# Earlier split of gated outputs and earlier output-projection partials beside the last mixer job of the A and B layers

A Trainium2 kernel in raw Bass, reviewed for correctness before it was run.

## The reference

~~~python
import math
import jax, jax.numpy as jnp
from jax import lax
import numpy as np
D_MODEL = 1024
BATCH = 1
SEQ = 1024
DEPTH = 4
DEC_BATCH = 1
DEC_SEQ = 32
PAST_LEN = 512
CHUNK = 64
N_MIXERS = 3
Q_BLOCK = 128
EPS = 1e-6
NEG = -1e30
MIX_W = D_MODEL
MEM_TOKENS = 256
MEM_HEADS = 4
MEM_HEAD_DIM = 64
MEM_W = MEM_HEADS * MEM_HEAD_DIM
BRANCH_W = MIX_W - MEM_W
GATE_W = MIX_W
A_HEADS = 12
A_HEAD_DIM = 64
A_BAND_CHUNKS = 8
A_PAST_ROWS = A_BAND_CHUNKS * CHUNK
A_REL_CLIP = 128
B_HEADS = 6
B_HEAD_DIM = 64
B_V_DIM = 2 * B_HEAD_DIM
C_HEADS = 12
C_NOPE = 64
C_ROPE = 32
C_V = 64
C_Q_LORA = 384
C_KV_LORA = 256
ROPE_BASE = 10000.0
N_A = (DEPTH + 2) // 3
N_B = (DEPTH + 1) // 3
N_C = DEPTH // 3
IN_A = 3 * A_HEADS * A_HEAD_DIM + MEM_W + GATE_W
IN_B = 2 * B_HEADS * 2 * B_HEAD_DIM + B_HEADS * B_V_DIM + MEM_W + GATE_W
IN_C = C_Q_LORA + C_KV_LORA + C_ROPE + MEM_W + GATE_W
kernel_name = "hybrid_chunk_stream_encoder_step"
def _rmsnorm(x, g):
    xf = x.astype(jnp.float32)
    y = xf * lax.rsqrt(jnp.mean(xf * xf, axis=-1, keepdims=True) + EPS)
    return (y * g.astype(jnp.float32)).astype(x.dtype)
def _past_pos(rows):
    return PAST_LEN - rows + jnp.arange(rows)
def _chunk_mask(q_pos, k_pos):
    return (k_pos[None, :] // CHUNK) <= (q_pos[:, None] // CHUNK)
def _sweep_queries(fn, q_pos, *qs):
    T = q_pos.shape[0]
    nb = T // Q_BLOCK
    to_blocks = lambda a: jnp.moveaxis(a.reshape((a.shape[0], nb, Q_BLOCK) + a.shape[2:]), 1, 0)
    out = lax.map(lambda args: fn(*args), (q_pos.reshape(nb, Q_BLOCK),) + tuple(to_blocks(a) for a in qs))
    out = jnp.moveaxis(out, 0, 1)
    return out.reshape((out.shape[0], T) + out.shape[3:])
def _rope(x, pos):
    d = x.shape[-1]
    half = d // 2
    inv = jnp.exp(-math.log(ROPE_BASE) * jnp.arange(half, dtype=jnp.float32) * 2.0 / d)
    ang = pos.astype(jnp.float32)[:, None] * inv[None, :]
    ang = ang.reshape((1, ang.shape[0]) + (1,) * (x.ndim - 3) + (half,))
    cos, sin = jnp.cos(ang), jnp.sin(ang)
    x1 = x[..., :half].astype(jnp.float32)
    x2 = x[..., half:].astype(jnp.float32)
    return jnp.concatenate([x1 * cos - x2 * sin, x2 * cos + x1 * sin], axis=-1).astype(x.dtype)
def _band_attend(q, k, v, q_pos, k_pos, rel_bias):
    s = jnp.einsum('bqhd,bkhd->bhqk', q, k, preferred_element_type=jnp.float32) * (A_HEAD_DIM ** -0.5)
    rel = jnp.clip(q_pos[:, None] - k_pos[None, :], -A_REL_CLIP, A_REL_CLIP) + A_REL_CLIP
    bias = jnp.moveaxis(rel_bias[rel], -1, 0).astype(jnp.float32)
    qc = q_pos[:, None] // CHUNK
    kc = k_pos[None, :] // CHUNK
    valid = (k_pos[None, :] >= 0) & (kc <= qc) & (kc >= qc - A_BAND_CHUNKS)
    p = jax.nn.softmax(jnp.where(valid, s + bias, NEG), axis=-1)
    return jnp.einsum('bhqk,bkhd->bqhd', p, v.astype(jnp.float32))
def _mixer_a(u, pos, rel_bias, past):
    B, T, _ = u.shape
    hd = A_HEADS * A_HEAD_DIM
    q, k, v = (u[..., n * hd:(n + 1) * hd].reshape(B, T, A_HEADS, A_HEAD_DIM) for n in range(3))
    if past is None:
        nc = T // CHUNK
        band = A_PAST_ROWS + CHUNK
        pad = ((0, 0), (A_PAST_ROWS, 0), (0, 0), (0, 0))
        kp, vp = jnp.pad(k, pad), jnp.pad(v, pad)
        qc = jnp.moveaxis(q.reshape(B, nc, CHUNK, A_HEADS, A_HEAD_DIM), 1, 0)
        def one_chunk(args):
            c, qb = args
            start = c * CHUNK
            kb = lax.dynamic_slice_in_dim(kp, start, band, axis=1)
            vb = lax.dynamic_slice_in_dim(vp, start, band, axis=1)
            q_pos = start + jnp.arange(CHUNK)
            k_pos = start - A_PAST_ROWS + jnp.arange(band)
            return _band_attend(qb, kb, vb, q_pos, k_pos, rel_bias)
        o = lax.map(one_chunk, (jnp.arange(nc), qc))
        o = jnp.moveaxis(o, 0, 1).reshape(B, T, hd)
        keep = min(A_PAST_ROWS, T)
        new = (k[:, T - keep:], v[:, T - keep:])
    else:
        ck, cv = past
        kk = jnp.concatenate([ck, k], axis=1)
        vv = jnp.concatenate([cv, v], axis=1)
        k_pos = jnp.concatenate([_past_pos(ck.shape[1]), pos])
        o = _band_attend(q, kk, vv, pos, k_pos, rel_bias).reshape(B, T, hd)
        new = (k, v)
    return o.astype(u.dtype), new
def _mixer_b(u, pos, lam_p, sub_g, lam_init, past):
    B, T, _ = u.shape
    qk_w = B_HEADS * 2 * B_HEAD_DIM
    q = u[..., :qk_w].reshape(B, T, B_HEADS, 2, B_HEAD_DIM)
    k = u[..., qk_w:2 * qk_w].reshape(B, T, B_HEADS, 2, B_HEAD_DIM)
    v = u[..., 2 * qk_w:].reshape(B, T, B_HEADS, B_V_DIM)
    lp = lam_p.astype(jnp.float32)
    lam = jnp.exp(jnp.sum(lp[0] * lp[1])) - jnp.exp(jnp.sum(lp[2] * lp[3])) + lam_init
    slopes = jnp.exp2(-8.0 * jnp.arange(1, B_HEADS + 1, dtype=jnp.float32) / B_HEADS)
    if past is None:
        kk, vv, k_pos = k, v, pos
    else:
        ck, cv = past
        kk = jnp.concatenate([ck, k], axis=1)
        vv = jnp.concatenate([cv, v], axis=1)
        k_pos = jnp.concatenate([_past_pos(ck.shape[1]), pos])
    def attend(q_pos, qb):
        s = jnp.einsum('bqhid,bkhid->bihqk', qb, kk, preferred_element_type=jnp.float32) * (B_HEAD_DIM ** -0.5)
        dist = jnp.abs(q_pos[:, None] - k_pos[None, :]).astype(jnp.float32)
        s = jnp.where(_chunk_mask(q_pos, k_pos), s - slopes[:, None, None] * dist[None], NEG)
        p = jax.nn.softmax(s, axis=-1)
        p_diff = p[:, 0] - lam * p[:, 1]
        return jnp.einsum('bhqk,bkhe->bqhe', p_diff, vv.astype(jnp.float32))
    o = _sweep_queries(attend, pos, q) if past is None else attend(pos, q)
    o = _rmsnorm(o, sub_g) * (1.0 - lam_init)
    return o.reshape(B, T, B_HEADS * B_V_DIM).astype(u.dtype), (k, v)
def _mixer_c(u, pos, q_norm_g, kv_norm_g, w_uq, w_ukv, past):
    B, T, _ = u.shape
    cq = u[..., :C_Q_LORA]
    ckv = u[..., C_Q_LORA:C_Q_LORA + C_KV_LORA]
    kr = u[..., C_Q_LORA + C_KV_LORA:C_Q_LORA + C_KV_LORA + C_ROPE]
    q = (_rmsnorm(cq, q_norm_g) @ w_uq).reshape(B, T, C_HEADS, C_NOPE + C_ROPE)
    q_nope, q_rope = q[..., :C_NOPE], _rope(q[..., C_NOPE:], pos)
    lat = _rmsnorm(ckv, kv_norm_g)
    kr = _rope(kr, pos)
    if past is None:
        lat_all, kr_all, k_pos = lat, kr, pos
    else:
        cl, cr = past
        lat_all = jnp.concatenate([cl, lat], axis=1)
        kr_all = jnp.concatenate([cr, kr], axis=1)
        k_pos = jnp.concatenate([_past_pos(cl.shape[1]), pos])
    kv = (lat_all @ w_ukv).reshape(B, lat_all.shape[1], C_HEADS, C_NOPE + C_V)
    k_nope, v = kv[..., :C_NOPE], kv[..., C_NOPE:]
    scale = (C_NOPE + C_ROPE) ** -0.5
    def attend(q_pos, qn, qr):
        s = (jnp.einsum('bqhd,bkhd->bhqk', qn, k_nope, preferred_element_type=jnp.float32)
             + jnp.einsum('bqhd,bkd->bhqk', qr, kr_all, preferred_element_type=jnp.float32)) * scale
        p = jax.nn.softmax(jnp.where(_chunk_mask(q_pos, k_pos), s, NEG), axis=-1)
        return jnp.einsum('bhqk,bkhd->bqhd', p, v.astype(jnp.float32))
    o = _sweep_queries(attend, pos, q_nope, q_rope) if past is None else attend(pos, q_nope, q_rope)
    return o.reshape(B, T, C_HEADS * C_V).astype(u.dtype), (lat, kr)
def _mem_attend(mq, mk, mv):
    s = jnp.einsum('bqhd,bmhd->bhqm', mq, mk, preferred_element_type=jnp.float32) * (MEM_HEAD_DIM ** -0.5)
    p = jax.nn.softmax(s, axis=-1)
    return jnp.einsum('bhqm,bmhd->bqhd', p, mv.astype(jnp.float32))
def _trunk(x, pos, mem_k, mem_v, past, norm_g, final_g, w_out, w_in_a, rel_bias_a, w_in_b, lambda_b,
           subln_g_b, w_in_c, q_norm_g_c, kv_norm_g_c, w_uq_c, w_ukv_c):
    new_a, new_b, new_c = [], [], []
    B, T, _ = x.shape
    for i in range(DEPTH):
        kind, j = i % N_MIXERS, i // N_MIXERS
        h = _rmsnorm(x, norm_g[i])
        u = h @ (w_in_a, w_in_b, w_in_c)[kind][j]
        n_mix = u.shape[-1] - MEM_W - GATE_W
        mix_u, mq, gate = u[..., :n_mix], u[..., n_mix:n_mix + MEM_W], u[..., n_mix + MEM_W:]
        if kind == 0:
            lp = None if past is None else (past[0][j], past[1][j])
            br, st = _mixer_a(mix_u, pos, rel_bias_a[j], lp)
            new_a.append(st)
        elif kind == 1:
            lp = None if past is None else (past[2][j], past[3][j])
            lam_init = 0.8 - 0.6 * math.exp(-0.3 * i)
            br, st = _mixer_b(mix_u, pos, lambda_b[j], subln_g_b[j], lam_init, lp)
            new_b.append(st)
        else:
            lp = None if past is None else (past[4][j], past[5][j])
            br, st = _mixer_c(mix_u, pos, q_norm_g_c[j], kv_norm_g_c[j], w_uq_c[j], w_ukv_c[j], lp)
            new_c.append(st)
        mo = _mem_attend(mq.reshape(B, T, MEM_HEADS, MEM_HEAD_DIM), mem_k[i], mem_v[i]).reshape(B, T, MEM_W)
        y = jnp.concatenate([br.astype(x.dtype), mo.astype(x.dtype)], axis=-1) * jax.nn.silu(gate)
        x = x + y @ w_out[i]
    return _rmsnorm(x, final_g), new_a, new_b, new_c
def setup_inputs(seed: int = 0) -> dict:
    key = jax.random.key(seed)
    ks = jax.random.split(key, 32)
    nrm = lambda k, shape, s: jax.random.normal(k, shape, jnp.float32) * s
    a_rows = min(A_PAST_ROWS, PAST_LEN)
    return {
        "x_prompt": nrm(ks[0], (BATCH, SEQ, D_MODEL), 1.0),
        "x_sample": nrm(ks[1], (DEC_BATCH, DEC_SEQ, D_MODEL), 1.0),
        "cache_a_k": nrm(ks[2], (N_A, DEC_BATCH, a_rows, A_HEADS, A_HEAD_DIM), 1.0),
        "cache_a_v": nrm(ks[3], (N_A, DEC_BATCH, a_rows, A_HEADS, A_HEAD_DIM), 1.0),
        "cache_b_k": nrm(ks[4], (N_B, DEC_BATCH, PAST_LEN, B_HEADS, 2, B_HEAD_DIM), 1.0),
        "cache_b_v": nrm(ks[5], (N_B, DEC_BATCH, PAST_LEN, B_HEADS, B_V_DIM), 1.0),
        "cache_c_lat": nrm(ks[6], (N_C, DEC_BATCH, PAST_LEN, C_KV_LORA), 1.0),
        "cache_c_rope": nrm(ks[7], (N_C, DEC_BATCH, PAST_LEN, C_ROPE), 1.0),
        "cache_mem_k": nrm(ks[8], (DEPTH, DEC_BATCH, MEM_TOKENS, MEM_HEADS, MEM_HEAD_DIM), 1.0),
        "cache_mem_v": nrm(ks[9], (DEPTH, DEC_BATCH, MEM_TOKENS, MEM_HEADS, MEM_HEAD_DIM), 1.0),
        "mem_prompt": nrm(ks[10], (BATCH, MEM_TOKENS, D_MODEL), 1.0),
        "norm_g": 1.0 + nrm(ks[11], (DEPTH, D_MODEL), 0.02),
        "final_g": 1.0 + nrm(ks[12], (D_MODEL,), 0.02),
        "mem_norm_g": 1.0 + nrm(ks[13], (DEPTH, D_MODEL), 0.02),
        "w_mem_kv": nrm(ks[14], (DEPTH, D_MODEL, 2 * MEM_W), D_MODEL ** -0.5),
        "w_out": nrm(ks[15], (DEPTH, MIX_W, D_MODEL), MIX_W ** -0.5),
        "w_in_a": nrm(ks[16], (N_A, D_MODEL, IN_A), D_MODEL ** -0.5),
        "rel_bias_a": nrm(ks[17], (N_A, 2 * A_REL_CLIP + 1, A_HEADS), 0.2),
        "w_in_b": nrm(ks[18], (N_B, D_MODEL, IN_B), D_MODEL ** -0.5),
        "lambda_b": nrm(ks[19], (N_B, 4, B_HEAD_DIM), 0.1),
        "subln_g_b": 1.0 + nrm(ks[20], (N_B, B_V_DIM), 0.02),
        "w_in_c": nrm(ks[21], (N_C, D_MODEL, IN_C), D_MODEL ** -0.5),
        "q_norm_g_c": 1.0 + nrm(ks[22], (N_C, C_Q_LORA), 0.02),
        "kv_norm_g_c": 1.0 + nrm(ks[23], (N_C, C_KV_LORA), 0.02),
        "w_uq_c": nrm(ks[24], (N_C, C_Q_LORA, C_HEADS * (C_NOPE + C_ROPE)), C_Q_LORA ** -0.5),
        "w_ukv_c": nrm(ks[25], (N_C, C_KV_LORA, C_HEADS * (C_NOPE + C_V)), C_KV_LORA ** -0.5),
    }
def reference(x_prompt, x_sample, cache_a_k, cache_a_v, cache_b_k, cache_b_v, cache_c_lat, cache_c_rope,
              cache_mem_k, cache_mem_v, mem_prompt, norm_g, final_g, mem_norm_g, w_mem_kv, w_out, w_in_a,
              rel_bias_a, w_in_b, lambda_b, subln_g_b, w_in_c, q_norm_g_c, kv_norm_g_c, w_uq_c, w_ukv_c):
    Bp = mem_prompt.shape[0]
    mem_k_p, mem_v_p = [], []
    for i in range(DEPTH):
        mkv = _rmsnorm(mem_prompt, mem_norm_g[i]) @ w_mem_kv[i]
        mem_k_p.append(mkv[..., :MEM_W].reshape(Bp, MEM_TOKENS, MEM_HEADS, MEM_HEAD_DIM))
        mem_v_p.append(mkv[..., MEM_W:].reshape(Bp, MEM_TOKENS, MEM_HEADS, MEM_HEAD_DIM))
    weights = (norm_g, final_g, w_out, w_in_a, rel_bias_a, w_in_b, lambda_b, subln_g_b,
               w_in_c, q_norm_g_c, kv_norm_g_c, w_uq_c, w_ukv_c)
    pos_p = jnp.arange(x_prompt.shape[1])
    y_prompt, na_p, nb_p, nc_p = _trunk(x_prompt, pos_p, mem_k_p, mem_v_p, None, *weights)
    pos_s = PAST_LEN + jnp.arange(x_sample.shape[1])
    past = (cache_a_k, cache_a_v, cache_b_k, cache_b_v, cache_c_lat, cache_c_rope)
    y_sample, na_s, nb_s, nc_s = _trunk(x_sample, pos_s, cache_mem_k, cache_mem_v, past, *weights)
    stk = lambda lst, n: jnp.stack([s[n] for s in lst])
    return (y_prompt, y_sample,
            stk(na_p, 0), stk(na_p, 1), stk(na_s, 0), stk(na_s, 1),
            stk(nb_p, 0), stk(nb_p, 1), stk(nb_s, 0), stk(nb_s, 1),
            stk(nc_p, 0), stk(nc_p, 1), stk(nc_s, 0), stk(nc_s, 1),
            jnp.stack(mem_k_p), jnp.stack(mem_v_p))
_drawn_inputs = setup_inputs
def setup_inputs(seed=0):
    import zlib
    import numpy as np
    out = dict(_drawn_inputs(seed))
    spreads = {}
    factors = {'cache_c_rope': 3.151,
     'final_g': 2.891,
     'mem_norm_g': 2.871,
     'rel_bias_a': 4.475,
     'subln_g_b': 8.0,
     'q_norm_g_c': 8.0,
     'kv_norm_g_c': 2.719}
    for name, (base, spread) in spreads.items():
        noise = np.random.default_rng([zlib.crc32(name.encode()), seed]).standard_normal(out[name].shape)
        drawn = base * np.exp(spread * noise) if base else spread * noise
        out[name] = __import__('jax').numpy.asarray(drawn.astype(out[name].dtype))
    for name, factor in factors.items():
        out[name] = (out[name] * factor).astype(out[name].dtype)
    return out
~~~

## The kernel before

This version passed the check below.

Parts that the change does not touch are left out, as marked.

~~~python
import math
from contextlib import ExitStack
import numpy as np
import concourse.bass as bass
from concourse import mybir
F32 = mybir.dt.float32
F32R = mybir.dt.float32r
ALU = mybir.AluOpType
ACT = mybir.ActivationFunctionType
D = 1024
KT = D // 128
SEQ, DEC, PAST = 1024, 32, 512
TOK = SEQ + DEC
KEYS = TOK + PAST
MEMT = 256
CHUNK_TOK = TOK // 3
CHUNK_KEY = KEYS // 4
DEPTH, CHUNK = 4, 64
BAND = 640
EPS = 1e-6
NEG = -1e30
Q_LORA, KV_LORA, ROPE = 384, 256, 32
SCALE_64 = 64.0 ** -0.5
SCALE_C = 96.0 ** -0.5
KINDS = "ABCA"
LAM_INIT = 0.8 - 0.6 * math.exp(-0.3 * 1)
PASSES = ((0, 0), (0, 1), (1, 0))
PV_PASSES = ((0, 0), (1, 0), (0, 1))
G_NORM, G_FINAL, G_MEM, G_SUB, G_Q, G_KV = 0, 32, 40, 72, 73, 76
N_GAINS = 78
PROB = 4928
class Tile:
    def __init__(self, q0, rows, segs, bias0):
        self.q0, self.rows, self.segs, self.bias0 = q0, rows, segs, bias0
        self.width = segs[-1][1] + segs[-1][2]
class Chunk:
    def __init__(self, cells, rects, mults):
        self.cells, self.rects, self.mults = cells, rects, mults
class Unit:
    def __init__(self, job, g, tiles, chunks, q0, qn):
        self.job, self.g, self.tiles, self.chunks = job, g, tiles, chunks
        self.q0, self.qn = q0, qn
        self.size = 2 * sum(t.width for t in tiles)
        self.decoded = g == 4
class Job:
    def __init__(self, n, kind, layer, index, tile):
        self.n, self.kind, self.layer, self.index, self.tile = n, kind, layer, index, tile
        self.v_turned, self.sides = [], {}
        self.units = units_of(self)
class Side:
    def __init__(self, n, weight, k_tiles, what, a, cols, dst, job, chunk, chunks, bank):
        self.n, self.weight, self.k_tiles, self.what = n, weight, k_tiles, what
        self.a, self.cols, self.dst, self.job = a, cols, dst, job
        self.chunk, self.chunks, self.bank = chunk, chunks, bank
        self.before = None
def key_segments(first, count):
    return [(first + a, a, min(512, count - a)) for a in range(0, count, 512)]
def token_chunks(total, size):
    return [(a, min(size, total - a)) for a in range(0, total, size)]
def prompt_tiles(kind, g):
    tiles, spans = [], []
    for t in (2 * g, 2 * g + 1):
        if kind == "M":
            k0, count, bias0 = 0, MEMT, 0
        elif kind == "A":
            k0 = max(0, t - 4)
            count, bias0 = (t + 1 - k0) * 128, 128 * (4 - min(t, 4))
        else:
            k0, count, bias0 = 0, (t + 1) * 128, 128 * (7 - t)
        tiles.append(Tile(128 * t, 128, key_segments(128 * k0, count), bias0))
        spans.append((k0, k0 + count // 128))
    return tiles, spans
def prompt_chunks(kind, spans):
    both = [b for b in range(spans[0][0], spans[1][1]) if all(x <= b < y for x, y in spans)]
    alone = [[b for b in range(x, y) if b not in both] for x, y in spans]
    column = lambda b, t: 128 * (b - spans[t][0])
    chunks = []
    if kind == "B":
        listed = [(b, (0, 1)) for b in both] + [(b, (t,)) for t in range(2) for b in alone[t]]
        for c in range(0, len(listed), 2):
            cells, mults = [], []
            for i, (b, ts) in enumerate(listed[c:c + 2]):
                cells += [(0, t, b, 128, column(b, t), 256 * i + 128 * t) for t in ts]
                mults.append((0, b, 128, 256 * i + 128 * ts[0], 128 * ts[0], 128 * len(ts)))
            chunks.append((cells, mults))
    else:
        for b in both:
            cells = [(lane, t, b, 128, column(b, t), 256 * lane + 128 * t) for lane in range(2) for t in range(2)]
            chunks.append((cells, [(lane, b, 128, 256 * lane, 256 * lane, 256) for lane in range(2)]))
        while any(alone):
            own = [x.pop(0) if x else None for x in alone]
            cells, mults = [], []
            for lane in range(2):
                for t, b in enumerate(own):
                    if b is not None:
                        at = 256 * lane + 128 * t
                        cells.append((lane, t, b, 128, column(b, t), at))
                        mults.append((lane, b, 128, at, at, 128))
            chunks.append((cells, mults))
    out = []
    for cells, mults in chunks:
        rects = []
        for at in sorted(x[5] for x in cells):
            if rects and rects[-1][1] + rects[-1][2] == at:
                rects[-1] = (128, rects[-1][1], rects[-1][2] + 128)
            else:
                rects.append((128, at, 128))
        out.append(Chunk(cells, rects, mults))
    return out
def decoded_unit(job):
    kind = job.kind
    if kind == "M":
        segs, keys = [(MEMT, 0, MEMT)], [(2, 128), (3, 128)]
    else:
        segs, keys = [(TOK, 0, PAST), (SEQ, PAST, DEC)], [(8 + i, 128) for i in range(4)] + [(12, DEC)]
    full = sum(n == 128 for _, n in keys)
    lanes = 1 if kind == "B" else 2
    cells, mults = [], []
    for i, (b, n) in enumerate(keys):
        for lane in range(lanes):
            at = DEC * (full * lane + i) if n == 128 else DEC * (full * lanes + lane)
            cells.append((lane, 0, b, n, 128 * i, at))
            mults.append((lane, b, n, at, 256 * lane, DEC))
    rects = [(128, 0, DEC * full * lanes)]
    if len(keys) > full:
        rects.append((DEC, DEC * full * lanes, DEC * lanes))
    tiles = [Tile(SEQ, DEC, segs, 384 if kind == "B" else 0)]
    return Unit(job, 4, tiles, [Chunk(cells, rects, mults)], SEQ, DEC)
def units_of(job):
    out = []
    for g in (0, 1, 2, 3) if job.kind == "M" else (1, 2, 0, 3):
        tiles, spans = prompt_tiles(job.kind, g)
        out.append(Unit(job, g, tiles, prompt_chunks(job.kind, spans), 256 * g, 256))
    return out + [decoded_unit(job)]
V_TURNS = {"M": [(0, [0, 128, 256, 384], 128)]}
V_TURNS["A"] = V_TURNS["B"] = [(0, [0, 128, 256, 384], 128), (4, [512, 640, 768, 896], 128), (12, [SEQ], DEC)]
V_TURNS["C"] = V_TURNS["A"] + [(8, [TOK, TOK + 128, TOK + 256, TOK + 384], 128)]
THIRDS, QUARTERS, KEY_QUARTERS = (token_chunks(TOK, CHUNK_TOK), token_chunks(TOK, TOK // 4),
                                  token_chunks(KEYS, CHUNK_KEY))
OPERANDS = {
    "M": [("mq", KT, THIRDS)],
    "A": [("q", KT, THIRDS), ("k", KT, THIRDS), ("v", KT, THIRDS)],
    "C": [("uqe", 3, THIRDS), ("uqo", 3, QUARTERS), ("ck", 2, KEY_QUARTERS), ("cv", 2, KEY_QUARTERS)],
}
OPERANDS["B"] = OPERANDS["A"]
C_ORDER = [("uqe", 0), ("ck", 0), ("uqe", 1), ("uqe", 2), ("ck", 1), ("uqo", 0), ("uqo", 1), ("ck", 2), ("uqo", 2),
           ("ck", 3), ("uqo", 3), ("cv", 0), ("cv", 1), ("cv", 2), ("cv", 3)]
C_CONV = {1: [(0, 0)], 2: [(0, 1)], 3: [(0, 2)], 4: [(0, 3), (1, 0)], 5: [(1, 1)], 6: [(1, 2)], 7: [(1, 3)]}
LATENT_ORDER = (5, 0, 1, 2, 3, 4)
BESIDE_LAST = (1, 0, 2, 0, 0)
BESIDE_FIRST = (1, 1, 2, 2, 1)
BESIDE = {"M": (0, 1, 1, 0, 0), "A": (2, 1, 3, 2, 1), "B": (2, 1, 3, 2, 1), "C": (3, 4, 3, 4, 1)}
LATE_GATES = (3, 4, 5)
AHEAD = {"M": 1, "A": 0, "B": 0, "C": 0}
OUT_ORDER = {"C": (6, 7, 0, 1, 2, 3, 4, 5), "A": (6, 0, 1, 2, 3, 4, 5, 7)}
OUT_ORDER["B"] = OUT_ORDER["A"]
OUT_EARLY = {"C": (6,), "A": (6, 0, 1, 2, 3, 4, 5)}
OUT_EARLY["B"] = OUT_EARLY["A"]
OUT_POOL = (6, 0, 1, 2, 3)
OUT_PARTS = {"A": (0, 0, 0, 0, 2, 2, 1, 1, 2, 1), "B": (0, 0, 0, 0, 2, 1, 2, 1, 2, 1)}
OUT_FIRST = 3
TAILS = ((5, 7), (7,), (7,))
TAIL_SLOTS = {(0, 5): 0, (0, 7): 1, (1, 7): 2, (2, 7): 3}
class Plan:
    def __init__(self):
        self.order = []
        self.weights = []
        self.sides = []
        self.jobs = []
        self.n_units = self.n_turns = self.n_pairs = self.n_scores = self.n_phases = 0
        self.bank_held = {0: None, 1: None}
        self.score_bank = {0: None, 1: None}
        self.unit_before = self.unit_done = None
        self.stored = None
        self.last_job, self.last_mixer = {}, {}
        self.last_side = {}
        self.sum_turns = {}
        self.gated = {}
        self.latent = {}
    def phase(self, name, **more):
        more["before"] = dict(turns=self.n_turns, scores=self.n_scores, unit=self.unit_done,
                              side=self.sides[-1] if self.sides else None)
        self.order.append(("phase", self.n_phases, name, more))
        self.n_phases += 1
    def weight(self, source, index, k_tiles, late=False):
        n = len(self.weights)
        self.weights.append((source, index, k_tiles, late))
        return n
    def used(self, *weights):
        for w in weights:
            if w + 2 < len(self.weights) and not self.weights[w + 2][3]:
                self.split(w + 2)
    def split(self, n):
        self.order.append(("wsplit", n))
        if n + 2 < len(self.weights) and not self.weights[n + 2][3]:
            self.order.append(("wload", n + 2))
    def job(self, kind, layer, index, tile):
        j = Job(len(self.jobs), kind, layer, index, tile)
        j.before = self.jobs[-1] if self.jobs else None
        j.stored_before = self.stored
        if kind in "AB":
            self.stored = j
        self.last_job[layer] = j
        if kind != "M":
            self.last_mixer[layer] = j
        self.gated[layer, tile] = j.units[-1]
        self.jobs.append(j)
        for u in j.units:
            u.n = self.n_units
            self.n_units += 1
            u.before = self.unit_before
            self.unit_before = u
            at = 0 if u.n % 2 == 0 else PROB - u.size
            u.at = []
            for t in u.tiles:
                u.at.append((at, at + t.width))
                at += 2 * t.width
            assert u.before is None or u.size + u.before.size <= PROB
        return j
    def side(self, weight, k_tiles, what, a, cols, dst, job, chunk, chunks, bank):
        s = Side(len(self.sides), weight, k_tiles, what, a, cols, dst, job, chunk, chunks, bank)
        s.before, s.unit_before = self.bank_held[bank], self.unit_done
        self.bank_held[bank] = s
        self.sides.append(s)
        return s
    def operand_sides(self, job, bank_of):
        listed = [(what, kt, c, len(chunks), a, n) for what, kt, chunks in OPERANDS[job.kind]
                  for c, (a, n) in enumerate(chunks)]
        if job.kind == "C" and job.index:
            listed.sort(key=lambda x: C_ORDER.index((x[0], x[2])))
        out = []
        for what, kt, c, chunks, a, n in listed:
            s = self.side(job.operand_weights[what], kt, what, a, n, None, job, c, chunks, bank_of(len(out)))
            job.sides.setdefault(what, []).append(s)
            out.append(s)
        return out
    def out_sides(self, layer, weights):
        return [self.side(w, KT - len(TAILS[f]), "opart", a, cols, f, layer, c, 3, 1)
                for f, w in enumerate(weights) for c, (a, cols) in enumerate(THIRDS)]
    def part(self, s, part, parts):
        self.order.append(("part", s, part, parts))
        if s.what == "opart" and part == parts - 1 and s.chunk == s.chunks - 1:
            self.order.append(("tailcopy", s))
        if part == parts - 1 and s.chunk == s.chunks - 1 and s.what != "mem":
            if s.what in ("k", "v"):
                self.order.append((s.what + "store", s.job))
            self.last_side[s.weight] = s
            if s.what == "latent":
                self.latent[s.dst] = s
            self.used(s.weight)
    def scores(self, u, t):
        tile = u.tiles[t]
        n = self.n_scores
        self.n_scores += 1
        banks = (0, 1) if tile.width > 512 else (t % 2,)
        found = [self.score_bank[b] for b in banks if self.score_bank[b] is not None]
        for b in banks:
            self.score_bank[b] = n
        tile.n, tile.after, tile.at = n, max(found) if found else None, 512 * banks[0]
        self.order.append(("S", u, t))
    def times_v(self, u, c):
        if c == 0:
            u.o_before = self.bank_held[0]
            self.bank_held[0] = u
        self.order.append(("pv", u, c))
    def turn(self, u, c):
        u.chunks[c].a, u.chunks[c].p = self.n_turns, self.n_pairs
        self.n_turns += 1
        self.n_pairs += 1
        self.order.append(("turn", u, c))
    def v_turn(self, job, v):
        job.v_turned.append(self.n_turns)
        self.n_turns += 1
        self.order.append(("vt", job, v))
    def memory(self, layer, t):
        self.part(self.side(None, KT, "mem", 0, MEMT, 4 * layer + t, None, t, 4, t % 2), 0, 1)
    def sum_of_squares(self, u):
        u.sum_turn = self.n_turns
        self.sum_turns[self.n_turns] = u
        self.n_turns += 1
        self.order.append(("bsum", u))
    def stream(self, jobs, late=(), out=(), gates=()):
        order = self.order
        first = jobs[0]
        beside = {}
        for j, nxt in zip(jobs, jobs[1:]):
            count, ahead = BESIDE[nxt.kind], AHEAD[nxt.kind]
            if nxt.kind == "M" and j.kind != "M":
                count, ahead = BESIDE_LAST, 0
            if j.kind == "M" and nxt.kind in "AB":
                count, ahead = BESIDE_FIRST, 2
            ends = [ahead + sum(count[:i + 1]) for i in range(5)]
            for u, a, n in zip(j.units, [ahead] + ends, count):
                beside[u.n] = (nxt, a, n)
        units = [u for j in jobs for u in j.units]
        for t in range(2):
            self.scores(units[0], t)
        for v in range(len(V_TURNS[first.kind])):
            self.v_turn(first, v)
        if first.kind in "AB":
            order.append(("vconv", first))
        order += [("N", units[0], 0), ("N", units[0], 1)]
        listed = []
        ahead = 2 if out or gates else AHEAD[jobs[1].kind]
        if ahead:
            listed = self.operand_sides(jobs[1], lambda c: 1)
            listed += [self.side(w, KT, "lgate", a, cols, t, None, c, 3, 1)
                       for t, w in zip(LATE_GATES, gates) for c, (a, cols) in enumerate(THIRDS)]
            for s in listed[:ahead]:
                self.part(s, 0, 1)
        for i, u in enumerate(units):
            nxt = units[i + 1] if i + 1 < len(units) else None
            sides = []
            if u.n in beside:
                job, a, n = beside[u.n]
                if a == 0 and u is job.before.units[0]:
                    listed = self.operand_sides(job, lambda c: 1)
                sides = listed[a:a + n]
            if gates:
                sides = listed[ahead + i:ahead + i + 1]
            if late and u is jobs[-1].units[0]:
                order += [("wload", w) for w in late]
            if out and i >= len(units) - 10:
                count, at = OUT_PARTS[KINDS[u.job.layer]], i - len(units) + 10
                if at == 4:
                    parts_of_out = self.out_sides(u.job.layer, out)
                if at >= 4:
                    sides = parts_of_out[sum(count[:at]):sum(count[:at + 1])]
            self.unit(u, u.before if i else None, nxt, sides, jobs, out)
            if u.job is jobs[-1] and u is u.job.units[3] and u.job.kind == "C":
                order += [("ysplit", u.job.layer, k) for k in OUT_EARLY["C"]]
            if out and u is jobs[-1].units[0] and KINDS[u.job.layer] == "B":
                self.early_y(u.job.layer, (5,))
            if u is jobs[-1].units[2]:
                for w in late:
                    self.split(w)
        last = self.unit_done = units[-1]
        self.times_v(last, len(last.chunks) - 1)
        order += [("evac", last), ("emul", last)]
        if last.job.kind == "B":
            self.sum_of_squares(last)
            order.append(("bmul", last))
    def early_y(self, layer, tiles):
        for k in tiles:
            self.order.append(("ysplit", layer, k))
            if k < OUT_FIRST:
                self.order.append(("xreload", layer, k))
    def unit(self, u, prev, nxt, sides, jobs, out=()):
        order = self.order
        job, n = u.job, len(u.chunks)
        at = job.units.index(u)
        early = {}
        if out and job is jobs[-2]:
            early = {3: {2: (1,)}}.get(at, {})
        following = next((j for j in jobs if j.n == job.n + 1), None)
        parts = [[] for _ in range(n)]
        for i, s in enumerate(sides):
            if n == 2 and len(sides) == 3 and job.kind == "C":
                parts[i > 0].append((s, 0, 1))
                continue
            own = list(range(n))[n * i // len(sides):n * (i + 1) // len(sides)] or [n * i // len(sides)]
            for p, c in enumerate(own):
                parts[c].append((s, p, len(own)))
        two = nxt is not None and len(nxt.tiles) == 2
        turns = [] if job is jobs[0] else list(range(len(V_TURNS[job.kind])))
        after_b = prev is not None and prev.job.kind == "B"
        if at == 4 and following is not None:
            order.append(("bprep", following))
        narrow = two and max(t.width for t in nxt.tiles) <= 512
        late_scores = two and not narrow and nxt.job.kind == "C" and n > 1
        for c in range(n):
            if c == 0 and at == 0 and prev is not None:
                self.times_v(prev, len(prev.chunks) - 1)
            self.turn(u, c)
            if c == 1 and late_scores:
                self.scores(nxt, 1)
            if c == 0:
                if prev is not None:
                    if at:
                        self.times_v(prev, len(prev.chunks) - 1)
                    order.append(("evac", prev))
                if out and job is jobs[-2] and at >= 3:
                    self.early_y(job.layer, (6, 0) if at == 3 else (2, 3))
                if nxt is not None:
                    self.scores(nxt, 0)
                if narrow:
                    self.scores(nxt, 1)
                if prev is not None:
                    order.append(("emul", prev))
                if at == 0 and turns:
                    self.v_turn(job, 0)
                if at == 0 and following is not None:
                    order.append(("kload", following))
                if at == 3 and following is not None:
                    order.append(("bload", following))
                if n == 1 and nxt is not None and not (two and not narrow):
                    order += [("N", nxt, t) for t in range(len(nxt.tiles))]
                if out and job is jobs[-2] and at == 4:
                    self.early_y(job.layer, (4,))
                if out and job is jobs[-1] and at == 0 and KINDS[job.layer] == "A":
                    self.early_y(job.layer, (5,))
                if parts[0]:
                    self.part(*parts[0][0])
                if two and not narrow and not late_scores:
                    self.scores(nxt, 1)
                if n == 1 and two and not narrow:
                    order += [("N", nxt, t) for t in range(2)]
                if n > 1 and nxt is not None:
                    order.append(("N", nxt, 0))
                for x in parts[0][1:]:
                    self.part(*x)
                if at == 1 and job is not jobs[0] and job.kind in "AB":
                    order.append(("vconv", job))
            else:
                if c == 1 and two:
                    order.append(("N", nxt, 1))
                self.times_v(u, c - 1)
                if at == 3 and following is not None and following.kind == "C":
                    order += [("conv", following, part, [i]) for part, i in C_CONV.get(c, [])]
                elif at == 3 and following is not None and c in (1, 3 if n > 4 else 2):
                    order.append(("conv", following, 0 if c == 1 else 1, [0, 1]))
                for x in parts[c]:
                    self.part(*x)
            self.early_y(job.layer, early.get(c, ()))
            if after_b and c == min(1, n - 1):
                self.sum_of_squares(prev)
            if after_b and c == min(3, n - 1):
                order.append(("bmul", prev))
            if at == 0 and len(turns) > 1 and c == min(1, n - 1):
                self.v_turn(job, 1)
            if at == 1 and c < len(turns) - 2:
                self.v_turn(job, c + 2)
            if at == 1 and c == n - 1 and following is not None:
                order.append(("vload", following))
        if at == 3 and following is not None and n == 2:
            order.append(("conv", following, 1, [0, 1]))
def course():
    p = Plan()
    w8 = 16
    layers = []
    for layer, kind in enumerate(KINDS):
        x = dict(kind=kind)
        if kind == "C":
            tiles = [p.weight("w8", w8 + i, KT) for i in (0, 1, 2, 3, 8, 4, 9, 5, 6, 7)]
            x["gates"], x["mq"], x["late_gates"] = tiles[:4] + tiles[5:6], tiles[4:7:2], tiles[7:]
        else:
            tiles = [p.weight("w8", w8 + i, KT) for i in (0, 1, 2, 3, 4, 5, 6, 8, 7)]
            x["gates"], x["mq"] = tiles[:7] + tiles[8:9], tiles[7:8]
        w8 += 10
        if kind == "C":
            x["latents"] = [p.weight("w8", w8 + i, KT) for i in LATENT_ORDER]
            w8 += 6
            source = dict(uqe=("wc_q", 0, 3), uqo=("wc_q", 1, 3), ck=("wc_kv", 0, 2), cv=("wc_kv", 1, 2))
            x["pairs"] = [{what: p.weight(source[what][0], 2 * i + source[what][1], source[what][2])
                           for what in (("uqe", "ck", "uqo", "cv") if i else ("uqe", "uqo", "ck", "cv"))}
                          for i in range(6)]
        else:
            x["pairs"] = [{what: p.weight("w8", w8 + 3 * i + c, KT) for c, what in enumerate("qkv")}
                          for i in range(6)]
            x["mq"].append(p.weight("w8", w8 - 1, KT))
            w8 += 18
        x["out"] = [p.weight("w8", w8 + i, KT, late=kind == "C" and i < 2) for i in range(KT)]
        w8 += KT
        layers.append(x)
    p.phase("memload", layer=0)
    p.phase("xload")
    p.order += [("wload", 0), ("wload", 1)]
    p.phase("norm", what="mem")
    p.order.append(("xsquare", 0))
    for t in range(4):
        p.order += [("mnorm", 0, 2 * t), ("mnorm", 0, 2 * t + 1), ("msplit", 0, t)]
        if t < 3:
            p.order.append(("xsquare", t + 1))
    p.order.append(("xsquare", 4))
    p.split(0)
    p.order.append(("xsquare", 5))
    p.split(1)
    p.order.append(("xsquare", 6))
    p.memory(0, 0)
    p.order.append(("xsquare", 7))
    p.phase("norm", what="h", layer=0)
    ph = p.n_phases - 1
    p.memory(0, 1)
    p.memory(0, 2)
    p.order.append(("hhi", ph, 0))
    p.memory(0, 3)
    p.phase("memstore", layer=0)
    p.order += [("hhi", ph, k) for k in range(1, KT)]
    for layer, x in enumerate(layers):
        kind = x["kind"]
        memory = [p.job("M", layer, j, 6 + j) for j in range(2 if kind == "C" else 1)]
        mixers = [p.job(kind, layer, i, i) for i in range(6)]
        if kind != "C":
            memory.append(p.job("M", layer, 1, 7))
        for j, w in zip(memory, x["mq"]):
            j.operand_weights = dict(mq=w)
        for j, w in zip(mixers, x["pairs"]):
            j.operand_weights = w
        p.phase("operands", layer=layer, kind=kind)
        p.order += [("kload", memory[0]), ("vload", memory[0])]
        p.phase("pair", weights=x["gates"][:2], layer=layer)
        p.used(x["gates"][0])
        p.phase("pair_read", layer=layer)
        p.used(x["gates"][1])
        n = 0
        for t, w in enumerate(x["gates"][2:]):
            if t == len(x["gates"]) - 3:
                for s in p.operand_sides(memory[0], lambda c: (n + c) % 2):
                    p.part(s, 0, 1)
                n += 1
                p.order += [("bprep", memory[0]), ("conv", memory[0], 0, [0, 1]), ("conv", memory[0], 1, [0, 1])]
            for c, (a, cols) in enumerate(THIRDS):
                p.part(p.side(w, KT, "gate", a, cols, t, None, c, 3, n % 2), 0, 1)
                n += 1
        p.order.append(("exp_table", kind))
        if kind == "C":
            p.stream(memory, gates=x["late_gates"])
            p.order.append(("exp_table", "latents"))
            p.phase("latents", weights=x["latents"])
            n = 0
            for t, w in zip(LATENT_ORDER, x["latents"]):
                for c, (a, cols) in enumerate(THIRDS):
                    p.part(p.side(w, KT, "latent", a, cols, t, None, c, 3, n % 2), 0, 1)
                    n += 1
                    p.order += {(3, 0): [("csquare", "cq", 0), ("csquare", "cq", 1)],
                                (3, 1): [("csum", "cq", 0), ("csum", "cq", 1), ("csquare", "cq", 2)],
                                (3, 2): [("csum", "cq", 2), ("croot", "cq")] + [("cscale", "cq", k) for k in range(3)],
                                (4, 0): [("csquare", "lat", 0)],
                                (4, 1): [("csum", "lat", 0)]}.get((t, c), [])
                if t == 5:
                    p.phase("key_rope")
            p.order += [("chalves", "cq", k) for k in range(3)]
            p.order.append(("csquare", "lat", 1))
            p.phase("latent_cache")
            for i, s in enumerate(p.operand_sides(mixers[0], lambda c: c % 2)):
                p.part(s, 0, 1)
                if i == 0:
                    p.order += [("csum", "lat", 1), ("croot", "lat")]
                if i == 2:
                    p.order += [("cscale", "lat", 0), ("cscale", "lat", 1)]
                if i == 4:
                    p.order += [("chalves", "lat", 0), ("chalves", "lat", 1)]
                if i == 10:
                    p.order += [("bprep", mixers[0]), ("conv", mixers[0], 0, [0, 1, 2, 3])]
            p.order.append(("conv", mixers[0], 1, [0, 1, 2, 3]))
            p.stream(mixers, x["out"][:2])
        else:
            p.stream(memory[:1] + mixers + memory[1:], out=x["out"][:OUT_FIRST])
        if layer < DEPTH - 1:
            p.phase("memload", layer=layer + 1)
        first = 0 if kind == "C" else OUT_FIRST
        p.phase("out", layer=layer, weights=x["out"], first=first)
        p.order += [("square", layer, f) for f in range(min(first, 2))]
        p.used(*x["out"][first:first + 2])
# ... lines 555 to 557 left out
        for f in range(first + 2, KT):
            p.order.append(("outtile", layer, f, x["out"][f]))
            p.used(x["out"][f])
            p.order.append(("square", layer, f))
            for t in {5: (1,), 6: (2, 3)}.get(f, ()) if first else (f - 2,):
                if t < 4 and layer < DEPTH - 1:
                    p.order += [("msplit", layer + 1, t), ("mnorm", layer + 1, 2 * t), ("mnorm", layer + 1, 2 * t + 1)]
# ... lines 565 to 578 left out
class Signal:
# ... lines 580 to 585 left out
    def upto(self, *key):
        return self.sem, self.values.get(key, 0) if not self.final else self.values[key]
    def all(self):
        return self.sem, self.final
# ... lines 590 to 594 left out
def encoder(nc, x_in, mem_in, w8, wc_q, wc_kv, gains_in, lambda_in, rel_in, kcache, vcache, lat_cache,
# ... lines 596 to 679 left out
    s_ps = [ctx.enter_context(nc.psum_tensor(f"scores{i}", [128, 1024], F32)) for i in range(2)]
    t_ps = [ctx.enter_context(nc.psum_tensor(f"turned{i}", [128, 512], F32)) for i in range(2)]
    acc = [ctx.enter_context(nc.psum_tensor(f"acc{i}", [128, 512], F32)) for i in range(2)]
    pair_banks = [s_ps[i // 2][:, 512 * (i % 2):512 * (i % 2) + 512] for i in range(4)] + [t[:, :] for t in t_ps]
    signals = []
    def signal(name):
        signals.append(Signal(ctx.enter_context(nc.semaphore(name))))
# ... lines 687 to 778 left out
    def y_lo_of(layer, k):
        if KINDS[layer] != "C" and k in OUT_POOL:
            return early_y_lo.upto(layer, k)
        return y_lo.upto(layer, k)
# ... lines 783 to 789 left out
    def sync_program(sp):
# ... lines 791 to 795 left out
        for item in plan.order:
# ... lines 797 to 806 left out
            elif name == "phase":
                _, ph, what, more = item
                if what == "norm":
                    norm_key = ph
                    if more["what"] == "mem":
                        sp.wait_ge(*rooted.upto(ph))
                        sp.dma_start(rstd_scr, mem_rstd[:, :]).then_inc(rstd_stored.mark("mem", by=16), 16)
                    for n, step in enumerate(norm_plan(more["what"], more.get("layer", 0))[3]):
                        if step[4] is not None:
                            sp.wait_ge(*normed.upto(ph, n))
# ... lines 817 to 934 left out
    def scalar_program(act):
# ... lines 936 to 991 left out
        for item in plan.order:
# ... lines 993 to 1008 left out
            elif name == "phase":
                _, ph, what, more = item
                if what == "norm":
                    if more["what"] == "h":
                        h_steps = norm_plan("h", more["layer"])[3]
                    norm(ph, more["what"], more.get("layer", 0))
                elif what == "pair_read":
                    layer = more["layer"]
# ... lines 1017 to 1199 left out
    def vector_program(dve):
# ... lines 1201 to 1223 left out
        for item in plan.order:
            name = item[0]
            if name == "phase":
                _, ph, what, more = item
                if what == "norm":
                    norm_key = ph
                    kind = more["what"]
                    _, _, _, steps = norm_plan(kind, more.get("layer", 0))
                    if steps:
                        dve.wait_ge(*rooted.upto(ph))
# ... lines 1234 to 1337 left out
            elif name == "ysplit":
                _, layer, k = item
                if KINDS[layer] == "C" or k not in OUT_POOL:
                    low_half_of_y(layer, k)
            elif name == "mnorm":
# ... lines 1343 to 1469 left out
    def pool_program(pool):
# ... lines 1471 to 1473 left out
        for item in plan.order:
# ... lines 1475 to 1517 left out
            elif name == "ysplit":
                _, layer, k = item
                if KINDS[layer] != "C" and k in OUT_POOL:
                    pool.wait_ge(*y_hi.upto(layer, k))
                    pool.tensor_tensor(h_v[:, 1, k, :], y_sb[:, k, :], h_v[:, 0, k, :].bitcast(F32),
# ... lines 1523 to 1529 left out
    def tensor_program(pe):
# ... lines 1531 to 1573 left out
        for item in plan.order:
            name = item[0]
            if name == "phase":
                _, ph, what, more = item
                before = more.get("before")
                if what == "norm":
                    norms[more["what"]] = ph
                    tiles, _, chunks, _ = norm_plan(more["what"], more.get("layer", 0))
                    if tiles and before["scores"]:
                        pe.wait_ge(*scores_biased.upto(before["scores"] - 1, 1))
# ... lines 1584 to 1829 left out
def kernel(**inputs):
# ... lines 1831 to 1884 left out
    for name in list(arrays):
        arrays[name] = np.ascontiguousarray(arrays[name])
        aps[name] = nc.dram_tensor(name, arrays[name].shape, F32, kind="ExternalInput").ap()
    for name, shape in outs.items():
        aps[name] = nc.dram_tensor(name, shape, F32, kind="ExternalOutput").ap()
    aps["x_scr"] = [nc.dram_tensor(f"x_scr{i}", (128, KT, TOK), F32, kind="Internal").ap() for i in range(DEPTH - 1)]
    aps["rstd_scr"] = nc.dram_tensor("rstd_scr", (128, MEMT), F32, kind="Internal").ap()
# ... lines 1892 to 1908 left out
~~~

## The change

The change moves work from the tail of each A and B layer into the last mixer job's attention units. The last memory job's query projection now finishes in that job's second unit (`BESIDE_LAST = (2, 1, 0, 0, 0)`). This frees the `h` halves sooner, so the gated tiles can be split into them from the end of that unit onward. The GPSIMD engine takes over the low half of tile 4, and the nine partial output projections start one unit earlier so that TensorE has filler work through the last mixer and memory units.

~~~diff
--- before.py
+++ after.py
@@ -146,19 +146,19 @@
 C_ORDER = [("uqe", 0), ("ck", 0), ("uqe", 1), ("uqe", 2), ("ck", 1), ("uqo", 0), ("uqo", 1), ("ck", 2), ("uqo", 2),
            ("ck", 3), ("uqo", 3), ("cv", 0), ("cv", 1), ("cv", 2), ("cv", 3)]
 C_CONV = {1: [(0, 0)], 2: [(0, 1)], 3: [(0, 2)], 4: [(0, 3), (1, 0)], 5: [(1, 1)], 6: [(1, 2)], 7: [(1, 3)]}
 LATENT_ORDER = (5, 0, 1, 2, 3, 4)
-BESIDE_LAST = (1, 0, 2, 0, 0)
+BESIDE_LAST = (2, 1, 0, 0, 0)
 BESIDE_FIRST = (1, 1, 2, 2, 1)
 BESIDE = {"M": (0, 1, 1, 0, 0), "A": (2, 1, 3, 2, 1), "B": (2, 1, 3, 2, 1), "C": (3, 4, 3, 4, 1)}
 LATE_GATES = (3, 4, 5)
 AHEAD = {"M": 1, "A": 0, "B": 0, "C": 0}
 OUT_ORDER = {"C": (6, 7, 0, 1, 2, 3, 4, 5), "A": (6, 0, 1, 2, 3, 4, 5, 7)}
 OUT_ORDER["B"] = OUT_ORDER["A"]
 OUT_EARLY = {"C": (6,), "A": (6, 0, 1, 2, 3, 4, 5)}
 OUT_EARLY["B"] = OUT_EARLY["A"]
-OUT_POOL = (6, 0, 1, 2, 3)
-OUT_PARTS = {"A": (0, 0, 0, 0, 2, 2, 1, 1, 2, 1), "B": (0, 0, 0, 0, 2, 1, 2, 1, 2, 1)}
+OUT_POOL = (6, 0, 1, 2, 3, 4)
+OUT_PARTS = {"A": (0, 0, 0, 2, 2, 1, 1, 1, 1, 1), "B": (0, 0, 0, 2, 1, 1, 2, 1, 1, 1)}
 OUT_FIRST = 3
 TAILS = ((5, 7), (7,), (7,))
 TAIL_SLOTS = {(0, 5): 0, (0, 7): 1, (1, 7): 2, (2, 7): 3}
 class Plan:
@@ -321,11 +321,11 @@
             if late and u is jobs[-1].units[0]:
                 order += [("wload", w) for w in late]
             if out and i >= len(units) - 10:
                 count, at = OUT_PARTS[KINDS[u.job.layer]], i - len(units) + 10
-                if at == 4:
+                if at == 3:
                     parts_of_out = self.out_sides(u.job.layer, out)
-                if at >= 4:
+                if at >= 3:
                     sides = parts_of_out[sum(count[:at]):sum(count[:at + 1])]
             self.unit(u, u.before if i else None, nxt, sides, jobs, out)
             if u.job is jobs[-1] and u is u.job.units[3] and u.job.kind == "C":
                 order += [("ysplit", u.job.layer, k) for k in OUT_EARLY["C"]]
@@ -350,9 +350,9 @@
         job, n = u.job, len(u.chunks)
         at = job.units.index(u)
         early = {}
         if out and job is jobs[-2]:
-            early = {3: {2: (1,)}}.get(at, {})
+            early = {1: {n - 1: (6,)}, 2: {n - 1: (1, 2)}}.get(at, {})
         following = next((j for j in jobs if j.n == job.n + 1), None)
         parts = [[] for _ in range(n)]
         for i, s in enumerate(sides):
             if n == 2 and len(sides) == 3 and job.kind == "C":
@@ -378,10 +378,10 @@
                 if prev is not None:
                     if at:
                         self.times_v(prev, len(prev.chunks) - 1)
                     order.append(("evac", prev))
-                if out and job is jobs[-2] and at >= 3:
-                    self.early_y(job.layer, (6, 0) if at == 3 else (2, 3))
+                if out and job is jobs[-2] and at in (2, 3):
+                    self.early_y(job.layer, (0,) if at == 2 else (3, 4))
                 if nxt is not None:
                     self.scores(nxt, 0)
                 if narrow:
                     self.scores(nxt, 1)
@@ -394,10 +394,8 @@
                 if at == 3 and following is not None:
                     order.append(("bload", following))
                 if n == 1 and nxt is not None and not (two and not narrow):
                     order += [("N", nxt, t) for t in range(len(nxt.tiles))]
-                if out and job is jobs[-2] and at == 4:
-                    self.early_y(job.layer, (4,))
                 if out and job is jobs[-1] and at == 0 and KINDS[job.layer] == "A":
                     self.early_y(job.layer, (5,))
                 if parts[0]:
                     self.part(*parts[0][0])
~~~

## The check

The check is the build for the chip, then a run in the instruction-level simulator with its race detector on. The run must end, and the outputs must be finite and agree with the reference within bounds. The ways it can end:

A. it passes
B. a data race: two accesses to the same memory (SBUF, PSUM or DRAM) that nothing orders, a PSUM bank conflict among them
C. a semaphore race: a wait that different increments can meet, or an increment or clear that is not ordered with a wait and can change what the wait sees
D. deadlock or hang: instructions wait on each other for ever, whether the build finds the cycle, the simulator stops, or the run times out
E. NaN or inf turns up in an output or on the way
F. wrong values: finite, but they differ from the reference by more than the check allows
G. a read of memory that was never written or still holds another tile's data, or an access out of bounds
H. the build refuses the kernel: no space, an operand or instruction that the hardware rules do not allow, or a check of the builder such as low-precision accumulation
I. the chip stops the program with an error

## The review, before the run

The stream of an A or B layer has 8 jobs of 5 units, 40 units in all. `at = i - len(units) + 10` therefore maps 0..4 to mixer 5 (units 30..34) and 5..9 to the last memory job (units 35..39).

**Counts.**
- `BESIDE_LAST` still sums to 3, the number of `mq` thirds.
- Both `OUT_PARTS` rows still sum to 9, which is 3 weights times 3 thirds.
- Unit 33 replaces `sides` with output parts, and `BESIDE_LAST` holds 0 there, so no `mq` side is lost. Safe.

**Reuse of `h_v`.** `ysplit` overwrites the `h` halves that the `mq` matmuls read.
- The third `mq` side covers all chunks of unit 31. Its last part comes from `for x in parts[c]` and precedes `early_y(..., early.get(c, ()))` at `n - 1`.
- Tile 6 is still the first split, so a wait attached to the first split still suits. The wait itself is in omitted lines, which leaves some risk of a race.

**Bank 1 order.** The `mq` sides are created at unit 30 and emitted by unit 31. The output sides are created at unit 33. The chain through `bank_held[1]` matches emission order. Safe.

**Weights.**
- `used(v)` in mixer 4 splits out0.
- `used(mq)` at unit 31 splits out1.
- `used(out0)` splits out2 after `tailcopy`. Safe.

**Tile 4 on GPSIMD.** The visible vector branch, pool branch and `y_lo_of` all test `OUT_POOL`. The operands are SBUF-side `y_sb` and `h_v`. Mixer 4's last product, and its `bmul` in a B layer, fall in unit 30, before the split at unit 33. Safe.

**x reload.** Each reload still follows its split. Tile 0 is reloaded in unit 32, before the first partial of f=0 in unit 33. Safe in plan order.

**Readiness of y for each partial.** This place deserves the least trust. `TAILS = ((5, 7), (7,), (7,))` is unchanged. Output f=0 omits y tiles 5 and 7, but f=1 and f=2 omit only tile 7. Their seven k tiles are 6,0,1,2,3,4,5, so every f=1 side reads y tile 5, which is mixer 5's own result.

Layer 0, kind A, with `(0, 0, 0, 2, 2, 1, 1, 1, 1, 1)`:
- Unit 33 takes f0c0 and f0c1. The splits of 3 and 4 precede them in chunk 0, so they are fine.
- Unit 34 takes f0c2 **and f1c0**. This decoded unit has `n == 1`, so both run whole in chunk 0.
- These are emitted in unit 35, starting with `self.times_v(prev, len(prev.chunks) - 1)`. `early_y(job.layer, (5,))` follows them.

TensorE therefore reaches f1c0 and must wait for the split of tile 5. That split needs unit 34's P·V, which sits later in TensorE's own stream. The Trainium skill's tensor-engine page says matmuls start and complete in program order, so nothing can overtake the wait.

The old row `(0,0,0,0,2,2,...)` put f1c0 in unit 35, chunk 1, after the split. The old version passed with the race detector on, so f1c0, the first use of tile 5, was ordered after its split, likely by a wait on tile 5 before f1c0.

Layer 1, kind B, has the same fault:
- The new row puts f1c0 in unit 35, but B's tile 5 split comes after the whole of unit 35.
- `sum_of_squares(prev)` and `bmul` come after `parts[1]` in that unit.
- The old row held f1 back until unit 36.

Both rows were shifted one unit earlier without adding tile 5 to `TAILS[1]`. The cycle is closed in the first layer. If the wait were missing, the result would be a race or stale values instead, but the passing predecessor argues against that.

**Numerics.** The arithmetic and pass order are unchanged.

Chances: A 4%, B 4%, C 2%, D 86%, E 0.5%, F 1.5%, G 1%, H 1%, I 0%.

Forecast: D.

## The result

The version deadlocked.

~~~text
DeadlockException: Deadlock detected!
simulate(): machine quiescent with 25 timeline(s) still parked — deadlock:
  core 0 I-11797: parked on SemWait { wait: SyncWait { sync_type: semaphore, id: 118, ant_name: Some("whi_made"), wait_mode: sem_ge_imm, wait_value: Some(32), wait_reg: None }, receive_overhead_ns: 35 }
  core 0 I-11799: parked on DeviceAcquire { device: Engine { engine: Pool, component: WAIT_STAGE }, role: OTHER, parts: DeviceParts { mask: 65535, mode: 0 } }
  core 0 I-11801: parked on DeviceAcquire { device: Engine { engine: Pool, component: WAIT_STAGE }, role: OTHER, parts: DeviceParts { mask: 65535, mode: 0 } }
  core 0 I-11803: parked on DeviceAcquire { device: Engine { engine: Pool, component: WAIT_STAGE }, role: OTHER, parts: DeviceParts { mask: 65535, mode: 0 } }
  core 0 I-11805: parked on DeviceAcquire { device: Engine { engine: Pool, component: WAIT_STAGE }, role: OTHER, parts: DeviceParts { mask: 65535, mode: 0 } }
  core 0 I-11807: parked on DeviceAcquire { device: Engine { engine: Pool, component: WAIT_STAGE }, role: OTHER, parts: DeviceParts { mask: 65535, mode: 0 } }
  core 0 I-11809: parked on DeviceAcquire { device: Engine { engine: Pool, component: WAIT_STAGE }, role: OTHER, parts: DeviceParts { mask: 65535, mode: 0 } }
  core 0 I-11811: parked on DeviceAcquire { device: Engine { engine: Pool, component: WAIT_STAGE }, role: OTHER, parts: DeviceParts { mask: 65535, mode: 0 } }
  core 0 I-11813: parked on DeviceAcquire { device: Engine { engine: Pool, component: WAIT_STAGE }, role: OTHER, parts: DeviceParts { mask: 65535, mode: 0 } }
  core 0 I-11821: parked on DeviceAcquire { device: Engine { engine: Pool, component: ISSUE_QUEUE }, role: OTHER, parts: DeviceParts { mask: 65535, mode: 0 } }
  core 0 I-17357: parked on DeviceAcquire { device: Engine { engine: PE, component: WAIT_STAGE }, role: OTHER, parts: DeviceParts { mask: 65535, mode: 0 } }
  core 0 I-17357: parked on SemWait { wait: SyncWait { sync_type: semaphore, id: 168, ant_name: Some("y_hi"), wait_mode: sem_ge_imm, wait_value: Some(7), wait_reg: None }, receive_overhead_ns: 29 }
  core 0 I-17359: parked on DeviceAcquire { device: Engine { engine: PE, component: WAIT_STAGE }, role: OTHER, parts: DeviceParts { mask: 65535, mode: 0 } }
  core 0 I-17361: parked on DeviceAcquire { device: Engine { engine: PE, component: WAIT_STAGE }, role: OTHER, parts: DeviceParts { mask: 65535, mode: 0 } }
  core 0 I-17364: parked on DeviceAcquire { device: Engine { engine: PE, component: WAIT_STAGE }, role: OT
~~~

## The repair

A later version passed the same check. Against the failing version:

~~~diff
--- before.py
+++ after.py
@@ -151,19 +151,19 @@
 BESIDE_FIRST = (1, 1, 2, 2, 1)
 BESIDE = {"M": (0, 1, 1, 0, 0), "A": (2, 1, 3, 2, 1), "B": (2, 1, 3, 2, 1), "C": (3, 4, 3, 4, 1)}
 LATE_GATES = (3, 4, 5)
 AHEAD = {"M": 1, "A": 0, "B": 0, "C": 0}
 OUT_ORDER = {"C": (6, 7, 0, 1, 2, 3, 4, 5), "A": (6, 0, 1, 2, 3, 4, 5, 7)}
 OUT_ORDER["B"] = OUT_ORDER["A"]
 OUT_EARLY = {"C": (6,), "A": (6, 0, 1, 2, 3, 4, 5)}
 OUT_EARLY["B"] = OUT_EARLY["A"]
 OUT_POOL = (6, 0, 1, 2, 3, 4)
-OUT_PARTS = {"A": (0, 0, 0, 2, 2, 1, 1, 1, 1, 1), "B": (0, 0, 0, 2, 1, 1, 2, 1, 1, 1)}
+OUT_PARTS = {"A": (0, 0, 0, 2, 1, 2, 1, 1, 1, 1), "B": (0, 0, 0, 1, 2, 0, 2, 1, 2, 1)}
 OUT_FIRST = 3
 TAILS = ((5, 7), (7,), (7,))
 TAIL_SLOTS = {(0, 5): 0, (0, 7): 1, (1, 7): 2, (2, 7): 3}
 class Plan:
     def __init__(self):
         self.order = []
         self.weights = []
         self.sides = []
         self.jobs = []
~~~

## Why

**The rows that cause it.** The fault is in the new `OUT_PARTS` rows, which start the partial output projections one unit earlier. `TAILS = ((5, 7), (7,), (7,))` stays as it was. Output f=0 skips y tiles 5 and 7. Outputs f=1 and f=2 skip only tile 7, so every side of f=1 needs y tile 5. Tile 5 is the product of the last mixer job.

**Layer 0, kind A.** The stream has 8 jobs of 5 units, so columns 0..4 of the row are units 30..34 and columns 5..9 are units 35..39. The failing row `(0, 0, 0, 2, 2, 1, 1, 1, 1, 1)` gives:
- Unit 33 takes the first two thirds of f=0.
- Unit 34 takes the last third of f=0 and the first third of f=1.

Unit 34 is mixer 5's decoded unit and has one chunk. Both sides are therefore emitted whole inside that chunk.

**Code order.** The waiter, f=1's first third, is emitted in unit 34. The work it depends on comes later:
1. Unit 35 opens with `self.times_v(prev, len(prev.chunks) - 1)`, which is unit 34's P·V on TensorE.
2. `evac` of unit 34 follows.
3. `self.early_y(job.layer, (5,))` follows those.

TensorE stops at f=1's wait for tile 5. That split needs the P·V standing behind the wait in TensorE's own stream. The Trainium skill's tensor-engine page says matmuls start and complete in program order, so no later matmul passes the wait.

**The message.** TensorE is parked on `y_hi` with `wait_value: Some(7)`. The early splits now run 6, 0, 1, 2, 3, 4, 5. With one increment per tile, the seventh is tile 5 of the first layer.

Pool's wait on `whi_made` for 32 looks like a consequence. Counting weights from zero, layer 0 uses 28 before its outputs, so the 32nd is weight 31. It is split by `used` only after f=1's last third. This reading assumes one increment per weight.

**Layer 1, kind B.** This layer has the same error in its plan but was never reached. The failing row puts f=1's first third in unit 35. B's tile 5 is split only after the whole of unit 35, and `bsum` and `bmul` are emitted after that unit's parts.

**The repair.** Only the two rows change.
- In A, `2, 1` becomes `1, 2` at units 34 and 35. The first third of f=1 now sits in unit 35 after the tile 5 split: in chunk 0, `early_y` stands before `if parts[0]:`.
- In B, unit 35 gets 0, so f=1 starts in unit 36, after the split. This is where the earlier passing version also started it.

This is a cure, because the consumer now follows its producers in TensorE's stream. Moving one f=0 third from unit 33 to unit 34 in B looks like balancing, since the cycle does not involve f=0.

`BESIDE_LAST`, the `OUT_POOL` entry for tile 4, the moved `early_y` calls and the `at == 3` start all remain in the passing version. None of them therefore causes the deadlock by itself.

**Not settled.** The lines that issue the `y_hi` wait and mark the semaphore are left out, so the identity of the parked instruction rests on the value 7. No run isolates the B row.

## On a chip

Yes, the kernel would hang on a chip. The cycle lies in TensorE's own program order, and the skill's hang page names an unsatisfiable set of semaphore waits as a cause of hangs. No chip run is shown.

## The review in hindsight

The review was right, in both the letter and the cause. The deciding step was to expand the `OUT_PARTS` row into named sides per unit ("Unit 34 takes f0c2 **and f1c0**") and set that beside `TAILS`, which shows f=1 reading tile 5. It then put f1c0 and unit 34's P·V in emission order and found the P·V behind the wait in the same engine's stream.

The semaphore value in the tool text, 7, fits the seven-tile list the review counted. Its conclusion on the unseen wait also held. It argued from the passing predecessor, where f1c0 was the first use of tile 5 and came after the split, that a wait likely exists; the pass shows that the two were ordered, not which wait orders them. That made a deadlock likelier than a race or stale values.

The repair moved f1c0 in both rows, as the review's account of layers 0 and 1 implies. The B half remains reasoning, because the run stopped before that layer. The items it closed as safe (`BESIDE_LAST`, tile 4 on GPSIMD, the x reloads and the weights) all survive in the version that passed.

## What to carry to other kernels

When a schedule table moves filler matmuls earlier, expand each row into the actual pieces per unit. For each piece, list the tiles it reads and find where the last of them is produced in emission order. If that production needs a later instruction of the same in-order engine, the semaphore that protects the data becomes a deadlock. Totals that still add up say nothing about this, so check each row at the boundary where a new output with a different set of inputs begins.
